# Rescheduling the expert-gather loop: per-quarter token reloads, early activation-table loads, and combine weights built after the next dot product

A Trainium2 kernel in raw Bass, reviewed for correctness before it was run.

## The reference

~~~python
import math
import jax, jax.numpy as jnp
from jax import lax
import numpy as np
D_MODEL = 1024
BATCH = 1
SEQ = 512
DEPTH = 1
DEC_BATCH = 8
DEC_SEQ = 16
PAST_LEN = 128
CHUNK = 64
N_HEADS = 8
HEAD_DIM = 64
V_DIM = 2 * HEAD_DIM
QK_WIDTH = N_HEADS * 2 * HEAD_DIM
ATTN_WIDTH = N_HEADS * V_DIM
ATTN_SCALE = HEAD_DIM ** -0.5
Q_BLOCK = 128
C_CONV = D_MODEL
CONV_K = 31
SPLITS = [QK_WIDTH, 2 * QK_WIDTH, 2 * QK_WIDTH + ATTN_WIDTH, 2 * QK_WIDTH + ATTN_WIDTH + 2 * C_CONV]
W_IN_COLS = SPLITS[-1] + 2 * D_MODEL
PEER_HEADS = 8
N_KEYS = 128
N_EXPERTS = N_KEYS * N_KEYS
PEER_TOPK = 16
D_KEY = 256
D_KEY_HALF = D_KEY // 2
PEER_BLOCK = 128
EPS = 1e-6
NEG_INF = -1e30
kernel_name = "chunk_causal_diffattn_conformer_peer"
def rms_norm(x, g):
    xf = x.astype(jnp.float32)
    y = xf * lax.rsqrt(jnp.mean(xf * xf, axis=-1, keepdims=True) + EPS)
    return (y * g.astype(jnp.float32)).astype(x.dtype)
def layer_norm(x, g, b):
    xf = x.astype(jnp.float32)
    mu = jnp.mean(xf, axis=-1, keepdims=True)
    xc = xf - mu
    y = xc * lax.rsqrt(jnp.mean(xc * xc, axis=-1, keepdims=True) + EPS)
    return (y * g.astype(jnp.float32) + b.astype(jnp.float32)).astype(x.dtype)
def diff_attend(q, k, v, lam, mask):
    s = jnp.einsum('bqhmd,bkhmd->bhmqk', q, k).astype(jnp.float32) * ATTN_SCALE
    if mask is not None:
        s = jnp.where(mask, s, NEG_INF)
    p = jax.nn.softmax(s, axis=-1)
    a = p[:, :, 0] - lam * p[:, :, 1]
    return jnp.einsum('bhqk,bkhe->bqhe', a, v.astype(jnp.float32))
def prompt_attention(q, k, v, lam):
    B, T = q.shape[0], q.shape[1]
    nb = T // Q_BLOCK
    qb = q.reshape(B, nb, Q_BLOCK, N_HEADS, 2, HEAD_DIM).transpose(1, 0, 2, 3, 4, 5)
    k_chunk = jnp.arange(T) // CHUNK
    def one(args):
        q_blk, i = args
        q_chunk = (i * Q_BLOCK + jnp.arange(Q_BLOCK)) // CHUNK
        mask = k_chunk[None, :] <= q_chunk[:, None]
        return diff_attend(q_blk, k, v, lam, mask)
    o = lax.map(one, (qb, jnp.arange(nb)))
    return o.transpose(1, 0, 2, 3, 4).reshape(B, T, N_HEADS, V_DIM)
def conv_branch(c, hist, w_dw, b_dw, g_cln, b_cln, w_conv_out):
    a, gate = jnp.split(c, 2, axis=-1)
    u = a * jax.nn.sigmoid(gate)
    full = jnp.concatenate([hist, u], axis=1)
    y = lax.conv_general_dilated(full, w_dw, window_strides=(1,), padding='VALID',
                                 dimension_numbers=('NWC', 'WIO', 'NWC'),
                                 feature_group_count=C_CONV) + b_dw
    y = jax.nn.silu(layer_norm(y, g_cln, b_cln))
    return y @ w_conv_out, full[:, -(CONV_K - 1):]
def peer(xn, w_pq, sub_keys, expert_u, expert_v):
    B, T, D = xn.shape
    n = B * T
    pad = (-n) % PEER_BLOCK
    xb = jnp.pad(xn.reshape(n, D), ((0, pad), (0, 0))).reshape(-1, PEER_BLOCK, D)
    def one(xt):
        q = (xt @ w_pq).reshape(PEER_BLOCK, PEER_HEADS, 2, D_KEY_HALF)
        s = jnp.einsum('thpd,hpkd->thpk', q, sub_keys).astype(jnp.float32)
        ts, ti = lax.top_k(s, PEER_TOPK)
        cand_s = (ts[:, :, 0, :, None] + ts[:, :, 1, None, :]).reshape(PEER_BLOCK, PEER_HEADS, PEER_TOPK * PEER_TOPK)
        cand_i = (ti[:, :, 0, :, None] * N_KEYS + ti[:, :, 1, None, :]).reshape(PEER_BLOCK, PEER_HEADS, PEER_TOPK * PEER_TOPK)
        best_s, best_j = lax.top_k(cand_s, PEER_TOPK)
        idx = jnp.take_along_axis(cand_i, best_j, axis=-1)
        g = jax.nn.softmax(best_s, axis=-1)
        u = expert_u[idx]
        act = jax.nn.gelu(jnp.einsum('thkd,td->thk', u, xt).astype(jnp.float32))
        w = (g * act).astype(xt.dtype)
        return jnp.einsum('thk,thkd->td', w, expert_v[idx])
    out = lax.map(one, xb).reshape(-1, D)[:n]
    return out.reshape(B, T, D)
def layer_forward(x, cache_k, cache_v, cache_conv, lambda_init,
                  g_mix, w_in, b_gate, g_qn, g_kn, lam_q1, lam_k1, lam_q2, lam_k2, g_sub,
                  w_attn_out, w_dw, b_dw, g_cln, b_cln, w_conv_out, w_out,
                  g_ffn, w_pq, sub_keys, expert_u, expert_v):
    B, T, _ = x.shape
    xn = rms_norm(x, g_mix)
    q, k, v, c, gt = jnp.split(xn @ w_in, SPLITS, axis=-1)
    q = rms_norm(q.reshape(B, T, N_HEADS, 2, HEAD_DIM), g_qn)
    k = rms_norm(k.reshape(B, T, N_HEADS, 2, HEAD_DIM), g_kn)
    v = v.reshape(B, T, N_HEADS, V_DIM)
    lam = (jnp.exp(jnp.sum(lam_q1.astype(jnp.float32) * lam_k1.astype(jnp.float32)))
           - jnp.exp(jnp.sum(lam_q2.astype(jnp.float32) * lam_k2.astype(jnp.float32)))
           + lambda_init)
    if cache_k is None:
        o = prompt_attention(q, k, v, lam)
        hist = jnp.zeros((B, CONV_K - 1, C_CONV), x.dtype)
    else:
        o = diff_attend(q, jnp.concatenate([cache_k, k], axis=1),
                        jnp.concatenate([cache_v, v], axis=1), lam, None)
        hist = cache_conv
    o = (rms_norm(o, g_sub) * (1.0 - lambda_init)).astype(x.dtype).reshape(B, T, ATTN_WIDTH)
    attn_out = o @ w_attn_out
    conv_out, conv_state = conv_branch(c, hist, w_dw, b_dw, g_cln, b_cln, w_conv_out)
    ga, gc = jnp.split(jax.nn.sigmoid((gt + b_gate).astype(jnp.float32)).astype(x.dtype), 2, axis=-1)
    h = x + (ga * attn_out + gc * conv_out) @ w_out
    y = h + peer(rms_norm(h, g_ffn), w_pq, sub_keys, expert_u, expert_v)
    return y, k, v, conv_state
def setup_inputs(seed: int = 0) -> dict:
    key = jax.random.key(seed)
    ks = jax.random.split(key, 32)
    f32 = jnp.float32
    def nrm(k, shape, scale):
        return jax.random.normal(k, shape, f32) * scale
    L = DEPTH
    return {
        "x_prompt": nrm(ks[0], (BATCH, SEQ, D_MODEL), 1.0),
        "x_sample": nrm(ks[1], (DEC_BATCH, DEC_SEQ, D_MODEL), 1.0),
        "cache_k": nrm(ks[2], (L, DEC_BATCH, PAST_LEN, N_HEADS, 2, HEAD_DIM), 1.0),
        "cache_v": nrm(ks[3], (L, DEC_BATCH, PAST_LEN, N_HEADS, V_DIM), 1.0),
        "cache_conv": nrm(ks[4], (L, DEC_BATCH, CONV_K - 1, C_CONV), 1.0),
        "g_mix": 1.0 + nrm(ks[5], (L, D_MODEL), 0.02),
        "w_in": nrm(ks[6], (L, D_MODEL, W_IN_COLS), D_MODEL ** -0.5),
        "b_gate": nrm(ks[7], (L, 2 * D_MODEL), 0.01),
        "g_qn": 1.0 + nrm(ks[8], (L, HEAD_DIM), 0.02),
        "g_kn": 1.0 + nrm(ks[9], (L, HEAD_DIM), 0.02),
        "lam_q1": nrm(ks[10], (L, HEAD_DIM), 0.1),
        "lam_k1": nrm(ks[11], (L, HEAD_DIM), 0.1),
        "lam_q2": nrm(ks[12], (L, HEAD_DIM), 0.1),
        "lam_k2": nrm(ks[13], (L, HEAD_DIM), 0.1),
        "g_sub": 1.0 + nrm(ks[14], (L, V_DIM), 0.02),
        "w_attn_out": nrm(ks[15], (L, ATTN_WIDTH, D_MODEL), ATTN_WIDTH ** -0.5),
        "w_dw": nrm(ks[16], (L, CONV_K, 1, C_CONV), CONV_K ** -0.5),
        "b_dw": nrm(ks[17], (L, C_CONV), 0.01),
        "g_cln": 1.0 + nrm(ks[18], (L, C_CONV), 0.02),
        "b_cln": nrm(ks[19], (L, C_CONV), 0.01),
        "w_conv_out": nrm(ks[20], (L, C_CONV, D_MODEL), C_CONV ** -0.5),
        "w_out": nrm(ks[21], (L, D_MODEL, D_MODEL), D_MODEL ** -0.5),
        "g_ffn": 1.0 + nrm(ks[22], (L, D_MODEL), 0.02),
        "w_pq": nrm(ks[23], (L, D_MODEL, PEER_HEADS * D_KEY), D_MODEL ** -0.5),
        "sub_keys": nrm(ks[24], (L, PEER_HEADS, 2, N_KEYS, D_KEY_HALF), D_KEY_HALF ** -0.5),
        "expert_u": nrm(ks[25], (L, N_EXPERTS, D_MODEL), D_MODEL ** -0.5),
        "expert_v": nrm(ks[26], (L, N_EXPERTS, D_MODEL), PEER_HEADS ** -0.5),
    }
def reference(x_prompt, x_sample, cache_k, cache_v, cache_conv,
              g_mix, w_in, b_gate, g_qn, g_kn, lam_q1, lam_k1, lam_q2, lam_k2, g_sub,
              w_attn_out, w_dw, b_dw, g_cln, b_cln, w_conv_out, w_out,
              g_ffn, w_pq, sub_keys, expert_u, expert_v):
    yp, ys = x_prompt, x_sample
    kp_l, vp_l, cp_l, ks_l, vs_l, cs_l = [], [], [], [], [], []
    for l in range(DEPTH):
        lambda_init = 0.8 - 0.6 * math.exp(-0.3 * l)
        w = (g_mix[l], w_in[l], b_gate[l], g_qn[l], g_kn[l], lam_q1[l], lam_k1[l],
             lam_q2[l], lam_k2[l], g_sub[l], w_attn_out[l], w_dw[l], b_dw[l], g_cln[l],
             b_cln[l], w_conv_out[l], w_out[l], g_ffn[l], w_pq[l], sub_keys[l],
             expert_u[l], expert_v[l])
        yp, kp, vp, cp = layer_forward(yp, None, None, None, lambda_init, *w)
        ys, kn, vn, cn = layer_forward(ys, cache_k[l], cache_v[l], cache_conv[l], lambda_init, *w)
        kp_l.append(kp); vp_l.append(vp); cp_l.append(cp)
        ks_l.append(kn); vs_l.append(vn); cs_l.append(cn)
    k_prompt = jnp.stack(kp_l)
    v_prompt = jnp.stack(vp_l)
    conv_prompt = jnp.stack(cp_l)
    k_sample = jnp.stack(ks_l)
    v_sample = jnp.stack(vs_l)
    conv_sample = jnp.stack(cs_l)
    return (yp, ys, k_prompt, v_prompt, conv_prompt, k_sample, v_sample, conv_sample)
_drawn_inputs = setup_inputs
def setup_inputs(seed=0):
    import zlib
    import numpy as np
    out = dict(_drawn_inputs(seed))
    spreads = {}
    factors = {'b_gate': 6.527,
     'g_qn': 3.113,
     'lam_q1': 132.067,
     'g_sub': 37.352,
     'b_dw': 3.855,
     'g_cln': 43.871,
     'b_cln': 83.431,
     'lam_q2': 28.728,
     'g_ffn': 16.35,
     'lam_k2': 8.0}
    for name, (base, spread) in spreads.items():
        noise = np.random.default_rng([zlib.crc32(name.encode()), seed]).standard_normal(out[name].shape)
        drawn = base * np.exp(spread * noise) if base else spread * noise
        out[name] = __import__('jax').numpy.asarray(drawn.astype(out[name].dtype))
    for name, factor in factors.items():
        out[name] = (out[name] * factor).astype(out[name].dtype)
    return out
~~~

## The kernel before

This version passed the check below.

Parts that the change does not touch are left out, as marked.

~~~python
import math
from contextlib import ExitStack
import concourse.bass as bass
from concourse import mybir
ALU = mybir.AluOpType
ACT = mybir.ActivationFunctionType
AX_X = mybir.AxisListType.X
F32 = mybir.dt.float32
U32 = mybir.dt.uint32
P = 128
D = 1024
DT = D // P
PROMPT = 512
TOK = 640
TILES = TOK // P
CHUNK = 64
HEADS = 8
DH = 64
STREAMS = 8
NEW = 16
PAST = 128
TAPS = 31
HIST = TAPS - 1
EPS = 1e-6
NEG = -1e30
SCALE = DH ** -0.5
LAMBDA_INIT = 0.8 - 0.6 * math.exp(-0.3 * 0)
PH = 8
TOPK = 16
NKEYS = 128
T_OF = (256, 256, STREAMS * NEW)
NT = (2, 2, 1)
FIRST_ROW = (0, 256, PROMPT)
FIRST_TILE = (0, 2, 4)
GROUPS = 3
LIVE = 2
DVE_TAPS = (14, 7, 7)
TAP_PARTS = 2
DIAGS = 16
GLU, QK, V, MERGE, OUT, PQ, BLOCKS = 0, 8, 16, 20, 36, 40, 48
W_RING = 3
SQUARES = 32
AUX = 27
ROOTS = 18
RZ = 19
GATHERS = TILES * PH * TOPK
PER_TILE = PH * TOPK
IDX_RING = 4
ROUTES = TILES * PH
C_GMIX, C_BGATE, C_BDW, C_GCLN, C_BCLN, C_GSUB, C_GQ, C_M, C_NM, C_EPS = 0, 8, 24, 32, 40, 48, 49, 51, 52, 53
C_I32, C_DW = 54, 86
COLS = C_DW + DT * TAPS
R_LAM, R_IOTA, R_GFFN = 0, 4 * DH, 4 * DH + TOPK
ROWS = R_GFFN
U_T = HIST + 256
U_S = HIST + NEW
# ... lines 57 to 65 left out
FIRST_CACHE = BLOCKS * LIVE + MERGE
LOADS = GROUPS * BLOCKS + STREAMS
# ... lines 68 to 73 left out
class Chain:
    def __init__(self, eng, sem):
        self.eng, self.sem, self.n = eng, sem, 0
    def did(self, instruction):
        self.n += 1
        instruction.then_inc(self.sem, 1)
    def settled(self):
        self.eng.wait_ge(self.sem, self.n)
    def restart(self):
        self.settled()
# ... lines 84 to 91 left out
class Weave:
# ... lines 93 to 96 left out
    def go_on(self):
        pieces = 0
        while True:
            if self.route < self.scored and pieces < 2 and self.i >= TOPK * (self.route - 2) + 3 * self.piece - 3:
                self.search(self.route, self.piece)
                self.piece += 1
                pieces += 1
                if self.piece == PIECES:
                    self.route, self.piece = self.route + 1, 0
            elif self.i < min(int(self.due), TOPK * self.route):
                if self.i == PER_TILE * (self.held + 1):
                    self.held += 1
                    self.due = self.i - HOLD
                else:
                    self.gather(self.i)
                    self.i += 1
            else:
                return
    def pay(self, cost):
        self.due += cost * GATHERS_PER_US
        self.go_on()
        self.due = min(self.due, self.i + 4.0)
    def close(self):
        while self.i < GATHERS:
            self.due = self.i + 1
            self.go_on()
GATHERS_PER_US = 0.40
HOLD = 5
COST_GLU = (7, 7, 5)
COST_CONV = (5, 5, 4)
COST_ATTEND = (5, 6, 6)
COST_ONORM = (1.5, 1.5, 1)
PIECES = 6
ATTEND_STEPS = (19, 19, 19)
class Front:
    def __init__(self):
        self.parts = {}
    def part(self, f):
        self.parts[f.__name__] = f
        return f
# ... lines 137 to 232 left out
H_AT = 124
# ... lines 234 to 238 left out
ITEMS = GATHERS + TILES
FIRST_SLOTS = 9
# ... lines 241 to 258 left out
SLOT, BEFORE, SLOTS = slot_plan()
def landed_in_slot(m):
    return 16 * sum(SLOT[k] == SLOT[m] for k in range(m + 1))
def encoder(nc, ctx, x, xT, wts, keys_d, cols_d, rows_d, consts_d, caches, hist, exp_uv,
            y_p, y_s, k_p, v_p, c_p, k_s, v_s, c_s):
    def sb(name, n):
        return ctx.enter_context(nc.sbuf_tensor(name, [P, n], F32))
    def sem(name):
        return ctx.enter_context(nc.semaphore(name))
# ... lines 268 to 277 left out
    psum = ctx.enter_context(nc.psum_tensor("psum", [P, 8, 512], F32))
    hx = nc.dram_tensor("hx", (TOK, 2 * D), F32).ap()
    scs = nc.dram_tensor("scs", (PH, P, TILES, 2 * NKEYS), F32).ap()
# ... lines 281 to 334 left out
    a_dot = [small[:, 64 + 4 * s:68 + 4 * s] for s in range(2)]
    a_act = [small[:, 72 + 4 * s:76 + 4 * s] for s in range(2)]
    w4 = small[:, 80:84]
    minus_lam, row_sign, gsub = lam[:, 4:5], lam[:, 5:6], lam[:, 7:8]
    col = lambda c: cols[:, c:c + 1]
    w_dw = cols[:, C_DW:C_DW + DT * TAPS].rearrange("p (c k) -> p c k", c=DT)
    eps = col(C_EPS)
    acc = psum[:, 0:2, :]
    bank = lambda n: psum[:, 2 + n % 3, :]
    aux = lambda a: psum[:, 5 + (0 if 1 <= a % AUX <= 8 else a % 2), :]
    conv_sum = psum[:, 6, :]
    s_lg, s_T = [psum[:, b, 0:256] for b in (4, 5)], [psum[:, b, 0:256] for b in (2, 3)]
    s_o = psum[:, 7, 256:320]
    p_lg = lambda u: psum[:, 2 + u % 3, :]
    p_T, p_o = psum[:, 5, :], psum[:, 7, 256:512]
    spread_ps = psum[:, 7, 0:32].rearrange("p (j k c) -> p j k c", j=4, k=2)
    keys_in, gffn_in, head_ready = sem("keys_in"), sem("gffn_in"), sem("head_ready")
    consts_in, hist_in, xT_in, x_in, xs_in = [sem(n) for n in ("consts_in", "hist_in", "xT_in", "x_in", "xs_in")]
    sc_stored, sc_landed = [[sem(f"{n}{s}") for s in range(2)] for n in ("sc_stored", "sc_landed")]
    w_landed = [sem(f"w_landed{s}") for s in range(W_RING)]
    uv_landed = [sem(f"uv_landed{s}") for s in range(SLOTS)]
    k_stored, v_stored, c_stored, y_stored = [sem(n) for n in ("k_stored", "v_stored", "c_stored", "y_stored")]
    hx_stored = [sem(f"hx_stored{n}") for n in range(TILES)]
    bd_zero, hist_zero, bd_ready, lam_sum, lam_exp, lam_ready = [sem(n) for n in (
        "bd_zero", "hist_zero", "bd_ready", "lam_sum", "lam_exp", "lam_ready")]
    blk_ps, blk_act, blk_dve = sem("blk_ps"), sem("blk_act"), sem("blk_dve")
    sq_ready, sq_used, aux_ps, aux_read, root_ready, rz_used = [sem(n) for n in ("sq_ready", "sq_used", "aux_ps", "aux_read", "root_ready", "rz_used")]
    xn_ready, gate_ready, tap, tail_kept, diag_made, diag_used, conv_ps, conv_added = [sem(n) for n in (
        "xn_ready", "gate_ready", "tap", "tail_kept", "diag_made", "diag_used", "conv_ps", "conv_added")]
    s_ps, s_max, s_exp, s_prob, s_pT, s_pTs, s_out, s_done = [sem("s_" + n) for n in (
        "logits", "max_ready", "exp_ready", "probs", "probsT_ps", "probsT", "out_ps", "out_done")]
    p_ps, p_max, p_exp, p_prob, p_pT, p_pTs, p_out, p_done, p_masked = [sem("p_" + n) for n in (
        "logits", "max_ready", "exp_ready", "probs", "probsT_ps", "probsT", "out_ps", "out_done", "masked")]
    s_masked = sem("s_masked")
    o_ready, y_cent, y_norm, y_ready, m_ready = [sem(n) for n in ("o_ready", "y_cent", "y_norm", "y_ready", "m_ready")]
    r_sq, r_ln, r_std, x2_ready, x2T_ps, x2T_done = [sem(n) for n in ("r_sq", "r_ln", "r_std", "x2_ready", "x2T_ps", "x2T_done")]
    sc_ready, best_ready, exp_ready, ig_ready, sp_ps, sp_done, idx_ready = [sem(n) for n in (
        "sc_ready", "best_ready", "gate_exp", "ig_ready", "sp_ps", "sp_done", "idx_ready")]
    dots, acted, diag_ready, v_used, y_done = [sem(n) for n in ("dots", "acted", "diag_ready", "v_used", "y_done")]
    dve_did = sem("dve_did")
    def tile_of(g, t):
        return FIRST_TILE[g] + t
    block = ctx.enter_context(nc.Block())
    @block.sync
    def _(sp):
        sp.dma_start(xn_r[:, 0:DT * T_OF[0]], xT[:, 0:DT * T_OF[0]]).then_inc(xT_in, 16)
        sp.dma_start(consts[:, :], consts_d).then_inc(consts_in, 16)
        sp.dma_start(cols[:, :], cols_d).then_inc(consts_in, 16)
        sp.dma_start(rows_t[:, :], rows_d[:, 0:ROWS]).then_inc(consts_in, 16)
        def load(at):
            slot, n = at % W_RING, block_at(at)
# ... lines 386 to 391 left out
        for at in range(W_RING, LOADS):
# ... lines 393 to 403 left out
            if b == 2:
                o = DT * sum(T_OF[:g])
                sp.dma_start(xn_r[:, 0:DT * T_OF[g]], xT[:, o:o + DT * T_OF[g]]).then_inc(xT_in, 16)
            if b == 2 and g == LIVE:
                sp.wait_ge(p_ps, 64)
                sp.wait_ge(k_stored, 16)
                sp.dma_start(us_r, hist).then_inc(hist_in, 16)
            if b == OUT + 2:
                sp.dma_start(h_t[g], x[FIRST_ROW[g]:FIRST_ROW[g] + T_OF[g], :].rearrange("(i p) n -> p i n", p=P)).then_inc(x_in, 16)
                sp.dma_start(gffn, rows_d[:, R_GFFN:R_GFFN + D]).then_inc(gffn_in, 16)
    @block.gpsimd
    def _(pool):
        nc.gpsimd.memset(u[:, :, 0:HIST], 0.0).then_inc(hist_zero, 1)
        def free(m):
            b = BEFORE[m]
            if b is not None:
# ... lines 420 to 422 left out
                else:
                    pool.wait_ge(v_used, (PER_TILE * tile + q - (q > H_AT)) // 4 + 1)
            elif SLOT[m] >= FIRST_SLOTS + 4:
                pool.wait_ge(blk_ps, GROUPS * BLOCKS)
# ... lines 427 to 432 left out
        for i in range(GATHERS):
# ... lines 434 to 436 left out
            if q == H_AT:
                m = h_item(tile)
                free(m)
                pool.wait_ge(hx_stored[tile], 32)
                pool.dma_start(uv[SLOT[m]][:, 0:D], hx[tile * P:(tile + 1) * P, 0:D]).then_inc(uv_landed[SLOT[m]], 16)
            k = PH * tile + h
            m = item_of(i)
# ... lines 444 to 454 left out
    def _(pe):
        front = Front()
        pe.wait_ge(consts_in, 48)
        def begin(n):
            pe.wait_ge(w_landed[position(n) % W_RING], landed_count(position(n)))
            if n >= 3:
                pe.wait_ge(blk_act if emptied_by_act((n - 3) % BLOCKS) else blk_dve, emptied(n - 3))
        def by_channel(n, g, part, rows_of, first=False):
            T = T_OF[g]
# ... lines 464 to 484 left out
        def aux_free(a):
            if 1 <= a % AUX <= 9:
                pe.wait_ge(aux_read, a)
            elif a >= 2:
                pe.wait_ge(aux_read, a - 1)
        def square_sum(a, s, n, weights):
            pe.wait_ge(sq_ready, s + 1)
            aux_free(a)
            nc.tensor.matmul(aux(a)[:, 0:n], weights, sq[s % 2][:, 0:n], start=True, stop=True).then_inc(aux_ps, 1)
        @front.part
        def norm(g):
# ... lines 496 to 520 left out
        def spread_read():
            pe.wait_ge(sp_done, in_7["spreads"])
            pe.wait_ge(idx_ready, in_7["spreads"])
        def output_read():
# ... lines 525 to 677 left out
        def scores(g, h):
            a = AUX * g + RZ + h
            T = T_OF[g]
# ... lines 681 to 701 left out
        def gather(i):
            if i % 4 != 1 or i < 4:
                return
            k = i // 4 - 1
            pe.wait_ge(diag_ready, k + 1)
            if k % 32 == 0 and k > 0:
                pe.wait_ge(y_done, k // 32)
            for s in range(2):
                for j in range(4):
                    last = nc.tensor.matmul(psum[32 * j:32 * j + 32, s, :], wst[k % 2][:, j, :], uv[SLOT[item_of(4 * k + j)]][:, D + s * 512:D + (s + 1) * 512],
                                            start=(k % 32 == 0), stop=(k % 32 == 31))
            last.then_inc(v_used, 1)
        @front.part
        def conv(g, j, part):
            T, M = T_OF[g], chunks(g)
            if j == 0 and part == 0:
                if g == LIVE:
                    pe.wait_ge(hist_in, 16)
                elif g == 0:
                    pe.wait_ge(hist_zero, 1)
# ... lines 722 to 732 left out
        walk(front, gather, search)
    @block.scalar
    def _(act):
        front = Front()
        act.wait_ge(lam_sum, 1)
        nc.scalar.activation(lam[:, 2:4], lam[:, 0:2], ACT.Exp).then_inc(lam_exp, 1)
        table = [None]
        def exp_and_log():
            if table[0] != "natural_log_exp_and_others":
                table[0] = "natural_log_exp_and_others"
                nc.scalar.preload_act_table_set(table[0])
        def own_table(name):
            table[0] = name
        def square(s, src, n):
            if s >= 2:
                before, r = divmod(s - 2, SQUARES)
                if r < 8:
                    act.wait_ge(sq_used, 16 * before + r + 1)
                elif r < 16:
                    act.wait_ge(aux_ps, AUX * before + 2 + r - 8)
                elif r < 24:
                    act.wait_ge(aux_ps, AUX * before + 11 + r - 16)
                else:
                    act.wait_ge(sq_used, 16 * before + 8 + r - 24 + 1)
            nc.scalar.activation(sq[s % 2][:, 0:n], src, ACT.Square).then_inc(sq_ready, 1)
        def root(g, i, n, scale):
            a, r = AUX * g + i, RZ * g + i
            act.wait_ge(aux_ps, a + 1)
            if r >= 2:
                act.wait_ge(rz_used, r - 1)
            exp_and_log()
            nc.scalar.activation(rz[r % 2][:, 0:n], aux(a)[:, 0:n], ACT.Ln, scale=scale, bias=eps).then_inc(aux_read, 1)
            act.wait_ge(aux_read, a + 1)
            nc.scalar.activation(rz[r % 2][:, 0:n], rz[r % 2][:, 0:n], ACT.Exp, scale=-0.5).then_inc(root_ready, 1)
        @front.part
        def norm(g):
            act.wait_ge(xT_in, 16 * (g + 1))
            for c in range(DT):
                square(SQUARES * g + c, xn[g][:, c, :], T_OF[g])
            root(g, 0, T_OF[g], 1.0 / D)
        @front.part
        def glu_out(g, j):
            n = block_number(g, GLU + j)
            T = T_OF[g]
            act.wait_ge(blk_ps, n + 1)
            if j >= 2:
                act.wait_ge(blk_dve, emptied(n - 2))
            own_table("sigmoid")
            nc.scalar.activation(sq[j % 2][:, 0:T], bank(n)[:, T:2 * T], ACT.Sigmoid).then_inc(gate_ready, 1)
        @front.part
        def qk_out(g, i):
            n = block_number(g, QK + i)
            T = T_OF[g]
            act.wait_ge(blk_ps, n + 1)
            if i < 2:
                act.wait_ge(blk_dve, emptied(block_number(g, GLU + 6 + i)))
            square(SQUARES * g + 8 + i, bank(n)[:, 0:2 * T], 2 * T)
            h = 2 * (i % 4)
            if i == 0 and g >= 1:
                for tile in range(FIRST_TILE[g]):
                    act.wait_ge(hx_stored[tile], 32)
            if i < 4:
                dst = q_o[g][:, h:h + 2, :]
# ... lines 796 to 804 left out
        def values_out(g, i):
            n = block_number(g, V + i)
            first = 2 * g
            if i == 0 and g == LIVE:
                act.wait_ge(hx_stored[3], 32)
            act.wait_ge(blk_ps, n + 1)
            if g == LIVE:
# ... lines 812 to 827 left out
                if g == LIVE:
                    act.wait_ge(blk_dve, emptied(block_number(g, GLU + 7)))
                    act.dma_start(c_s, us_r).then_inc(c_stored, 16)
            if i == 2 and g == LIVE:
                act.wait_ge(bd_zero, 1)
                act.wait_ge(head_ready, 8 * g + 4)
                for m in range(2):
                    part = slice(m * DH, (m + 1) * DH)
                    nc.scalar.activation(bd_r.rearrange("p (s h m q) -> p s h m q", s=STREAMS, h=HEADS, m=2)[part, :, :, m, :],
                                         q_o[g].rearrange("p h (s q) -> p s h q", s=STREAMS)[part], ACT.Copy).then_inc(bd_ready, 1)
        def attend_streams(k):
            if k < 16:
                act.wait_ge(s_max, k + 1)
                if k >= 4:
                    act.wait_ge(s_pT, k - 3)
                exp_and_log()
                nc.scalar.activation(sp_probs[k % 4], s_lg[k % 2], ACT.Exp, bias=s_nmx[k % 2], scale=SCALE, accum_out=s_den[k % 2]).then_inc(s_exp, 1)
            if k >= 3 and k < 19:
                n = k - 3
                s, half = divmod(n, 2)
                act.wait_ge(s_out, n + 1)
                if n == 0:
                    act.wait_ge(bd_ready, 2)
                nc.scalar.activation(q_o[LIVE][:, 4 * half:4 * half + 4, NEW * s:NEW * (s + 1)], s_o.rearrange("p (h q) -> p h q", h=4),
                                     ACT.Copy).then_inc(s_done, 1)
        def attend_prompt(g, k):
            base = 16 * g
            if k < 16:
                n = (2 * g + k % 2 + 1) * P
                act.wait_ge(p_max, base + k + 1)
                if k >= 2:
                    act.wait_ge(p_pT, base + k - 1)
                exp_and_log()
                for j in range(2):
                    nc.scalar.activation(probs[k % 2][:, j, 0:n], p_lg(2 * (base + k) + j)[:, 0:n], ACT.Exp,
                                         bias=nmx[k % 2][:, j:j + 1], scale=SCALE, accum_out=den[k % 2][:, j:j + 1]).then_inc(p_exp, 1)
            if 2 <= k < 18:
                c = k - 2
                n = (2 * g + c % 2 + 1) * P
                act.wait_ge(p_pT, base + c + 1)
                if c >= 2:
                    act.wait_ge(p_out, base + c - 1)
                nc.scalar.activation(diffT[c % 2][:, 0:n], p_T[:, 0:n], ACT.Copy).then_inc(p_pTs, 1)
            if k >= 4 and k % 2 == 0:
                h = (k - 4) // 2
# ... lines 873 to 897 left out
            if h < HEADS:
                square(SQUARES * g + 16 + h, q_o[g][:, h, :], T_OF[g])
            if h >= 1:
                root(g, 9 + h, T_OF[g], 1.0 / P)
        @front.part
        def lnsq(g):
            T = T_OF[g]
            for j in range(DT):
                act.wait_ge(y_cent, DT * g + j + 1)
                square(SQUARES * g + 24 + j, y[g][:, j, :], T)
            root(g, 18, T, 1.0 / D)
            for j in range(DT):
                act.wait_ge(y_norm, DT * g + j + 1)
                own_table("silu")
                nc.scalar.activation(y[g][:, j, :], y[g][:, j, :], ACT.Silu, bias=col(C_BCLN + j), scale=col(C_GCLN + j)).then_inc(y_ready, 1)
        @front.part
        def gates_out(g, j):
            n = block_number(g, MERGE + 2 * j)
            T = T_OF[g]
            act.wait_ge(blk_ps, n + 1)
            if j >= 2:
                act.wait_ge(blk_dve, emptied(n - 3))
            own_table("sigmoid")
            nc.scalar.activation(sq[j % 2][:, 0:T], bank(n)[:, 0:T], ACT.Sigmoid, bias=col(C_BGATE + j))
            nc.scalar.activation(sq[j % 2][:, T:2 * T], bank(n)[:, T:2 * T], ACT.Sigmoid, bias=col(C_BGATE + DT + j)).then_inc(blk_act, 1)
        @front.part
        def rows(g):
            act.wait_ge(blk_dve, emptied(block_number(g, OUT + 3)))
            for t in range(NT[g]):
                n = tile_of(g, t)
                if n >= 1:
                    act.wait_ge(r_std, n)
                nc.scalar.activation(x2[g][:, t, :], h_t[g][:, t, :], ACT.Square, accum_out=ss).then_inc(r_sq, 1)
                act.wait_ge(r_sq, n + 1)
                if n >= 1:
                    act.wait_ge(x2_ready, n)
                exp_and_log()
                nc.scalar.activation(hstd, ss, ACT.Ln, scale=1.0 / D, bias=eps).then_inc(r_ln, 1)
                act.wait_ge(r_ln, n + 1)
                nc.scalar.activation(rstd, hstd, ACT.Exp, scale=-0.5).then_inc(r_std, 1)
                act.dma_start(hx[n * P:(n + 1) * P, 0:D], h_t[g][:, t, :]).then_inc(hx_stored[n], 16)
                act.wait_ge(x2_ready, n + 1)
                act.dma_start(hx[n * P:(n + 1) * P, D:2 * D], x2[g][:, t, :]).then_inc(hx_stored[n], 16)
                act.wait_ge(x2T_ps, n + 1)
                for c in range(2):
                    last = nc.scalar.activation(xn[g][:, 4 * c:4 * c + 4, t * P:(t + 1) * P], psum[:, 5 + c, :].rearrange("p (c t) -> p c t", c=4), ACT.Copy)
                last.then_inc(x2T_done, 1)
        @front.part
        def query_out(g, h):
            n = block_number(g, PQ + h)
            T = T_OF[g]
            act.wait_ge(blk_ps, n + 1)
            if h >= 2:
                act.wait_ge(aux_ps, AUX * g + RZ + h - 1)
            nc.scalar.activation(qs[h % 2][:, 0:2 * T], bank(n)[:, 0:2 * T], ACT.Copy).then_inc(blk_act, 1)
        @front.part
        def scores_out(g, h):
            a = AUX * g + RZ + h
            n = 8 * g + h
            act.wait_ge(aux_ps, a + 1)
# ... lines 958 to 961 left out
            act.sem_inc(aux_read, 1)
            act.dma_start(scs[h, :, FIRST_TILE[g]:FIRST_TILE[g] + NT[g], :], sc_out[h % 2][:, 0:NT[g] * 256].rearrange("p (t k) -> p t k", t=NT[g])
                          ).then_inc(sc_stored[n % 2], 16)
        def search(n, piece):
            tile, h = divmod(n, PH)
            if piece == 0:
                stored = 8 * (tile // 2) + h
                act.wait_ge(sc_stored[stored % 2], 16 * (stored // 2 + 1))
                if n >= 2:
                    act.wait_ge(best_ready, n - 1)
                act.dma_start(sc[n % 2].rearrange("p m k -> p (m k)"), scs[h, :, tile, :]).then_inc(sc_landed[n % 2], 16)
            elif piece == 3:
                act.wait_ge(best_ready, n + 1)
                exp_and_log()
                nc.scalar.activation(ex, bs, ACT.Exp, bias=nb, accum_out=esum).then_inc(exp_ready, 1)
        def gather(i):
            tile, q = divmod(i, PER_TILE)
            if i % 4 == 0 and i > 0:
                k = i // 4 - 1
                act.wait_ge(dots, 4 * k + 4)
                if k >= 2:
                    act.wait_ge(diag_ready, k - 1)
                own_table("gelu")
                nc.scalar.activation(a_act[k % 2], a_dot[k % 2], ACT.Gelu_apprx_tanh).then_inc(acted, 1)
            if q == 0 and tile < TILES:
                act.wait_ge(hx_stored[tile], 32)
                if tile >= 1:
                    act.wait_ge(dots, PER_TILE * tile)
                for a in range(4):
                    act.dma_start(xs[32 * a:32 * a + 32, :, :], hx[tile * P:(tile + 1) * P, D:2 * D].rearrange("(j t) n -> t j n", j=4)).then_inc(xs_in, 16)
            if (q == 7 and tile >= 1) or i == GATHERS + 1:
                act.wait_ge(y_done, tile)
                act.dma_start(y_s if tile == TILES else y_p[(tile - 1) * P:tile * P, :], uv[SLOT[h_item(tile - 1)]][:, 0:D]).then_inc(y_stored, 16)
        @front.part
        def diags(g, j, part):
            if j == 0 and part == 0:
                act.wait_ge(head_ready, 8 * (g + 1))
                act.wait_ge(aux_ps, AUX * g + 9)
            M = chunks(g)
            for m in range(M * part // TAP_PARTS, M * (part + 1) // TAP_PARTS):
                k = DVE_TAPS[g] + m
                d = diags_before(g) + chunks(g) * j + m
# ... lines 1004 to 1013 left out
    def _(dve):
        front = Front()
        steps = Chain(dve, dve_did)
        did, settled = steps.did, steps.settled
        dve.wait_ge(consts_in, 48)
        for k in range(2):
            did(nc.vector.tensor_tensor(lam_tmp[:, k * DH:(k + 1) * DH], rows_t[:, 2 * k * DH:(2 * k + 1) * DH],
                                        rows_t[:, (2 * k + 1) * DH:(2 * k + 2) * DH], ALU.mult))
        did(nc.vector.tensor_scalar(gsub, col(C_GSUB), 1.0 - LAMBDA_INIT, None, ALU.mult))
        settled()
        nc.vector.tensor_reduce(lam[:, 0:2], lam_tmp.rearrange("p (k d) -> p k d", k=2), AX_X, ALU.add).then_inc(lam_sum, 1)
# ... lines 1025 to 1034 left out
        def norm(g):
            T = T_OF[g]
# ... lines 1037 to 1047 left out
        def glu_out(g, j):
            n = block_number(g, GLU + j)
            T = T_OF[g]
            if j == 0 and g == LIVE:
                dve.wait_ge(hist_in, 16)
            if j == 0 and g == 0:
                dve.wait_ge(hist_zero, 1)
# ... lines 1055 to 1057 left out
            if g == LIVE:
                nc.vector.tensor_tensor(u_s[:, j, :, HIST:], bank(n)[:, 0:T].rearrange("p (s t) -> p s t", s=STREAMS),
                                        sq[j % 2][:, 0:T].rearrange("p (s t) -> p s t", s=STREAMS), ALU.mult).then_inc(blk_dve, 1)
            else:
                nc.vector.tensor_tensor(u[:, j, HIST:], bank(n)[:, 0:T], sq[j % 2][:, 0:T], ALU.mult).then_inc(blk_dve, 1)
        @front.part
        def heads(g, i):
            T = T_OF[g]
# ... lines 1066 to 1071 left out
            else:
                dst = kT[:, h:h + 2, g * T:(g + 1) * T]
            nc.vector.tensor_tensor(dst, dst, r, ALU.mult).then_inc(head_ready, 1)
            dve.wait_ge(head_ready, 8 * g + i + 1)
            dve.sem_inc(rz_used, 1)
# ... lines 1077 to 1084 left out
        def conv(g, j, part):
            T = T_OF[g]
# ... lines 1087 to 1092 left out
            for k in range(DVE_TAPS[g] * part // TAP_PARTS, DVE_TAPS[g] * (part + 1) // TAP_PARTS):
                src = u_s[:, j, :, k:k + NEW] if g == LIVE else u[:, j, k:k + T]
                w = w_dw[:, j, k:k + 1]
                if k == 0:
                    nc.vector.tensor_scalar(dst, src, w, col(C_BDW + j), ALU.mult, ALU.add).then_inc(tap, 1)
                else:
                    dve.wait_ge(tap, taps_before(g) + DVE_TAPS[g] * j + k)
                    nc.vector.scalar_tensor_tensor(dst, src, w, dst, ALU.mult, ALU.add).then_inc(tap, 1)
            if j == DT - 1 and part == TAP_PARTS - 1 and g == 0:
                nc.vector.tensor_copy(tails, u[:, :, 256:256 + HIST]).then_inc(tail_kept, 1)
        def attend_streams(k):
# ... lines 1104 to 1110 left out
            if 1 <= k <= 16:
# ... lines 1112 to 1116 left out
                settled()
                nc.vector.tensor_scalar(sp_probs[n % 4], sp_probs[n % 4], s_rden[n % 2][:, 1:2], None, ALU.mult).then_inc(s_prob, 1)
            if k < 16:
                s = k // 2
# ... lines 1121 to 1129 left out
                settled()
                nc.vector.tensor_scalar(s_nmx[k % 2], s_mx[k % 2], -SCALE, None, ALU.mult).then_inc(s_max, 1)
        def attend_prompt(g, k):
            base = 16 * g
            if 1 <= k <= 16:
# ... lines 1135 to 1141 left out
                nc.vector.scalar_tensor_tensor(probs[c % 2][:, 0, 0:n], probs[c % 2][:, 0, 0:n], rden[c % 2][:, 0:1], probs[c % 2][:, 1, 0:n],
                                               ALU.mult, ALU.add).then_inc(p_prob, 1)
            if k < 16:
                n = (2 * g + k % 2 + 1) * P
# ... lines 1146 to 1153 left out
                settled()
                nc.vector.tensor_scalar(nmx[k % 2], mx[k % 2], -SCALE, None, ALU.mult).then_inc(p_max, 1)
        @front.part
        def attend(g, k):
# ... lines 1158 to 1173 left out
        def onorm(g, h):
            if h >= 1:
                n = HEADS * g + h
                r = root(g, 9 + h)
                nc.vector.scalar_tensor_tensor(q_o[g][:, h - 1, :], q_o[g][:, h - 1, :], gsub, r[:, 0:T_OF[g]], ALU.mult, ALU.mult).then_inc(o_ready, 1)
                dve.wait_ge(o_ready, n)
                dve.sem_inc(rz_used, 1)
        @front.part
        def lnsq(g):
            T = T_OF[g]
            r = root(g, 18)
            for j in range(DT):
                nc.vector.tensor_tensor(y[g][:, j, :], y[g][:, j, :], r[:, 0:T], ALU.mult).then_inc(y_norm, 1)
            dve.wait_ge(y_norm, DT * (g + 1))
            dve.sem_inc(rz_used, 1)
            steps.restart()
        @front.part
        def merge_out(g, j):
            n = block_number(g, MERGE + 2 * j + 1)
            T = T_OF[g]
# ... lines 1194 to 1199 left out
            both = rz[j % 2]
            nc.vector.tensor_tensor(both[:, 0:2 * T], bank(n)[:, 0:2 * T], sq[j % 2][:, 0:2 * T], ALU.mult).then_inc(blk_dve, 1)
            dve.wait_ge(blk_dve, emptied(n))
            nc.vector.tensor_tensor(m_of[g][:, j, :], both[:, 0:T], both[:, T:2 * T], ALU.add).then_inc(m_ready, 1)
        @front.part
        def out_out(g, i):
            n = block_number(g, OUT + i)
            if i == 0:
                dve.wait_ge(x_in, 16 * (g + 1))
                dve.wait_ge(m_ready, DT * (g + 1))
            part = slice(i * 256, (i + 1) * 256)
# ... lines 1211 to 1214 left out
        def rows(g):
            for t in range(NT[g]):
                n = tile_of(g, t)
                dve.wait_ge(r_std, n + 1)
                dve.wait_ge(gffn_in, 16 * (g + 1))
                nc.vector.scalar_tensor_tensor(x2[g][:, t, :], h_t[g][:, t, :], rstd, gffn, ALU.mult, ALU.mult).then_inc(x2_ready, 1)
        def search(n, piece):
            s = sc[n % 2]
# ... lines 1223 to 1243 left out
            elif piece == 3:
# ... lines 1245 to 1247 left out
                did(nc.vector.tensor_scalar(nb, bs[:, 0:1], -1.0, None, ALU.mult))
                settled()
                nc.vector.max(bs[:, 8:16], cand2).then_inc(best_ready, 1)
                dve.wait_ge(best_ready, n + 1)
                did(nc.vector.max_index(bj[:, 8:16], bs[:, 8:16], cand2))
            elif piece == 4:
                settled()
                did(nc.vector.tensor_scalar(ab[0], bj, 4, None, ALU.logical_shift_right))
                did(nc.vector.tensor_scalar(ab[1], bj, TOPK - 1, None, ALU.bitwise_and))
                settled()
                for k in range(2):
                    did(nc.vector.tensor_tensor(eq[k], ab[k][:, :, None].to_broadcast([P, TOPK, TOPK]),
                                                iota16[:, None, :].to_broadcast([P, TOPK, TOPK]), ALU.is_equal))
                settled()
                for k in range(2):
                    did(nc.vector.tensor_tensor(eq[k], eq[k], ti[:, k:k + 1, :].to_broadcast([P, TOPK, TOPK]), ALU.mult))
                settled()
                for k in range(2):
                    did(nc.vector.tensor_reduce(ij[k], eq[k], AX_X, ALU.add))
                dve.wait_ge(exp_ready, n + 1)
                did(nc.vector.reciprocal(er, esum))
                settled()
                if n >= 4:
                    dve.wait_ge(sp_ps, n - 3)
                did(nc.vector.tensor_scalar(ig[n % 4][:, 16:32], ex, er, None, ALU.mult))
                did(nc.vector.scalar_tensor_tensor(ig[n % 4][:, 0:16], ij[0], float(NKEYS), ij[1], ALU.mult, ALU.add))
                settled()
                dve.sem_inc(ig_ready, 1)
            elif piece == 5:
                dve.wait_ge(sp_ps, n + 1)
                nc.vector.tensor_copy(res[n % IDX_RING], spread_ps[:, :, 1, :]).then_inc(sp_done, 1)
                nc.vector.tensor_copy(idx[n % IDX_RING].rearrange("p (j c) -> p j c", j=4), spread_ps[:, :, 0, :]).then_inc(idx_ready, 1)
        def gather(i):
            tile, q = divmod(i, PER_TILE)
            if i % 4 == 0 and i > 0:
                k = i // 4 - 1
                n = k // 4
                dve.wait_ge(acted, k + 1)
                dve.wait_ge(sp_done, n + 1)
                did(nc.vector.tensor_tensor(w4, a_act[k % 2], res[n % IDX_RING][:, :, k % 4], ALU.mult))
                settled()
                if k >= 2:
                    dve.wait_ge(v_used, k - 1)
                nc.vector.tensor_tensor(wst[k % 2], cols[:, None, C_I32:C_I32 + 32].to_broadcast([P, 4, 32]), w4[:, :, None].to_broadcast([P, 4, 32]),
                                        ALU.mult).then_inc(diag_ready, 1)
            if (q == 5 and tile >= 1) or i == GATHERS + 1:
                m = h_item(tile - 1)
                dve.wait_ge(v_used, 32 * tile)
                dve.wait_ge(uv_landed[SLOT[m]], landed_in_slot(m))
                both = uv[SLOT[m]][:, 0:D].rearrange("p (s n) -> p s n", s=2)
                nc.vector.tensor_tensor(both, both, acc, ALU.add).then_inc(y_done, 1)
            if i >= GATHERS:
                return
            if q == 0:
                dve.wait_ge(xs_in, 64 * (tile + 1))
            k, j = divmod(i, 4)
            if k >= 2 and j == 0:
                dve.wait_ge(acted, k - 1)
            m = item_of(i)
            dve.wait_ge(uv_landed[SLOT[m]], landed_in_slot(m))
            row = uv[SLOT[m]][:, 0:D]
            nc.vector.tensor_tensor_reduce(row, row, xs[:, j, :], 1.0, 0.0, ALU.mult, ALU.add, a_dot[k % 2][:, j:j + 1]).then_inc(dots, 1)
        walk(front, gather, search)
def program(nc, *args):
    with ExitStack() as ctx:
        encoder(nc, ctx, *args)
def lay_out(inp):
    import numpy as np
    c = np.ascontiguousarray
    f = np.float32
    x = np.concatenate([inp["x_prompt"].reshape(PROMPT, D), inp["x_sample"].reshape(STREAMS * NEW, D)])
    by_column = lambda a: a.reshape(-1, P).T
    m = (np.arange(P) // NEW % 2).astype(f)[:, None]
    i32 = (np.arange(P)[:, None] % 32 == np.arange(32)[None, :]).astype(f)
    twice = lambda a: np.concatenate([a, a])[:, None]
    cols = np.concatenate([by_column(inp[n][0]) for n in ("g_mix", "b_gate", "b_dw", "g_cln", "b_cln", "g_sub")]
                          + [twice(inp["g_qn"][0]), twice(inp["g_kn"][0]), m, 1 - m, np.full((P, 1), EPS, f), i32,
                             inp["w_dw"][0].reshape(TAPS, DT, P).transpose(2, 1, 0).reshape(P, DT * TAPS)], axis=1)
# ... lines 1326 to 1350 left out
def kernel(**inputs):
# ... lines 1352 to 1356 left out
    args = [nc.dram_tensor(n, a.shape, mybir.dt.from_np(a.dtype), kind="ExternalInput").ap() for n, a in arrays.items()]
    shapes = [(PROMPT, D), (STREAMS * NEW, D), (P, HEADS * PROMPT), (PROMPT, D), (P, DT * HIST), (P, HEADS * STREAMS * NEW), (STREAMS * NEW, D),
              (P, DT * STREAMS * U_S)]
    outs = [nc.dram_tensor(f"out_{i}_dram", s, F32, kind="ExternalOutput").ap() for i, s in enumerate(shapes)]
# ... lines 1361 to 1370 left out
~~~

## The change

The change aims to take waiting out of the expert-gather pipeline. The token tile `xs` is reloaded in four pieces, each with its own semaphore, as soon as the last dot product that reads that piece is done. Activation tables are requested by set name before the semaphore waits, so that the load overlaps the wait. On the vector engine, the combine weights of one group of four experts are built after the first dot product of the next group, which gives the gelu time to finish, and `HOLD` drops from 5 to 3.

~~~diff
--- before.py
+++ after.py
@@ -120,9 +120,9 @@
         while self.i < GATHERS:
             self.due = self.i + 1
             self.go_on()
 GATHERS_PER_US = 0.40
-HOLD = 5
+HOLD = 3
 COST_GLU = (7, 7, 5)
 COST_CONV = (5, 5, 4)
 COST_ATTEND = (5, 6, 6)
 COST_ONORM = (1.5, 1.5, 1)
@@ -348,9 +348,10 @@
     p_lg = lambda u: psum[:, 2 + u % 3, :]
     p_T, p_o = psum[:, 5, :], psum[:, 7, 256:512]
     spread_ps = psum[:, 7, 0:32].rearrange("p (j k c) -> p j k c", j=4, k=2)
     keys_in, gffn_in, head_ready = sem("keys_in"), sem("gffn_in"), sem("head_ready")
-    consts_in, hist_in, xT_in, x_in, xs_in = [sem(n) for n in ("consts_in", "hist_in", "xT_in", "x_in", "xs_in")]
+    consts_in, hist_in, xT_in, x_in = [sem(n) for n in ("consts_in", "hist_in", "xT_in", "x_in")]
+    xs_in = [sem(f"xs_in{j}") for j in range(4)]
     sc_stored, sc_landed = [[sem(f"{n}{s}") for s in range(2)] for n in ("sc_stored", "sc_landed")]
     w_landed = [sem(f"w_landed{s}") for s in range(W_RING)]
     uv_landed = [sem(f"uv_landed{s}") for s in range(SLOTS)]
     k_stored, v_stored, c_stored, y_stored = [sem(n) for n in ("k_stored", "v_stored", "c_stored", "y_stored")]
@@ -741,9 +742,11 @@
             if table[0] != "natural_log_exp_and_others":
                 table[0] = "natural_log_exp_and_others"
                 nc.scalar.preload_act_table_set(table[0])
         def own_table(name):
-            table[0] = name
+            if table[0] != name:
+                table[0] = name
+                nc.scalar.preload_act_table_set(name)
         def square(s, src, n):
             if s >= 2:
                 before, r = divmod(s - 2, SQUARES)
                 if r < 8:
@@ -756,12 +759,12 @@
                     act.wait_ge(sq_used, 16 * before + 8 + r - 24 + 1)
             nc.scalar.activation(sq[s % 2][:, 0:n], src, ACT.Square).then_inc(sq_ready, 1)
         def root(g, i, n, scale):
             a, r = AUX * g + i, RZ * g + i
+            exp_and_log()
             act.wait_ge(aux_ps, a + 1)
             if r >= 2:
                 act.wait_ge(rz_used, r - 1)
-            exp_and_log()
             nc.scalar.activation(rz[r % 2][:, 0:n], aux(a)[:, 0:n], ACT.Ln, scale=scale, bias=eps).then_inc(aux_read, 1)
             act.wait_ge(aux_read, a + 1)
             nc.scalar.activation(rz[r % 2][:, 0:n], rz[r % 2][:, 0:n], ACT.Exp, scale=-0.5).then_inc(root_ready, 1)
         @front.part
@@ -773,12 +776,12 @@
         @front.part
         def glu_out(g, j):
             n = block_number(g, GLU + j)
             T = T_OF[g]
+            own_table("sigmoid_and_others")
             act.wait_ge(blk_ps, n + 1)
             if j >= 2:
                 act.wait_ge(blk_dve, emptied(n - 2))
-            own_table("sigmoid")
             nc.scalar.activation(sq[j % 2][:, 0:T], bank(n)[:, T:2 * T], ACT.Sigmoid).then_inc(gate_ready, 1)
         @front.part
         def qk_out(g, i):
             n = block_number(g, QK + i)
@@ -836,12 +839,12 @@
                     nc.scalar.activation(bd_r.rearrange("p (s h m q) -> p s h m q", s=STREAMS, h=HEADS, m=2)[part, :, :, m, :],
                                          q_o[g].rearrange("p h (s q) -> p s h q", s=STREAMS)[part], ACT.Copy).then_inc(bd_ready, 1)
         def attend_streams(k):
             if k < 16:
+                exp_and_log()
                 act.wait_ge(s_max, k + 1)
                 if k >= 4:
                     act.wait_ge(s_pT, k - 3)
-                exp_and_log()
                 nc.scalar.activation(sp_probs[k % 4], s_lg[k % 2], ACT.Exp, bias=s_nmx[k % 2], scale=SCALE, accum_out=s_den[k % 2]).then_inc(s_exp, 1)
             if k >= 3 and k < 19:
                 n = k - 3
                 s, half = divmod(n, 2)
@@ -853,12 +856,12 @@
         def attend_prompt(g, k):
             base = 16 * g
             if k < 16:
                 n = (2 * g + k % 2 + 1) * P
+                exp_and_log()
                 act.wait_ge(p_max, base + k + 1)
                 if k >= 2:
                     act.wait_ge(p_pT, base + k - 1)
-                exp_and_log()
                 for j in range(2):
                     nc.scalar.activation(probs[k % 2][:, j, 0:n], p_lg(2 * (base + k) + j)[:, 0:n], ACT.Exp,
                                          bias=nmx[k % 2][:, j:j + 1], scale=SCALE, accum_out=den[k % 2][:, j:j + 1]).then_inc(p_exp, 1)
             if 2 <= k < 18:
@@ -906,19 +909,19 @@
                 act.wait_ge(y_cent, DT * g + j + 1)
                 square(SQUARES * g + 24 + j, y[g][:, j, :], T)
             root(g, 18, T, 1.0 / D)
             for j in range(DT):
+                own_table("silu_and_others")
                 act.wait_ge(y_norm, DT * g + j + 1)
-                own_table("silu")
                 nc.scalar.activation(y[g][:, j, :], y[g][:, j, :], ACT.Silu, bias=col(C_BCLN + j), scale=col(C_GCLN + j)).then_inc(y_ready, 1)
         @front.part
         def gates_out(g, j):
             n = block_number(g, MERGE + 2 * j)
             T = T_OF[g]
+            own_table("sigmoid_and_others")
             act.wait_ge(blk_ps, n + 1)
             if j >= 2:
                 act.wait_ge(blk_dve, emptied(n - 3))
-            own_table("sigmoid")
             nc.scalar.activation(sq[j % 2][:, 0:T], bank(n)[:, 0:T], ACT.Sigmoid, bias=col(C_BGATE + j))
             nc.scalar.activation(sq[j % 2][:, T:2 * T], bank(n)[:, T:2 * T], ACT.Sigmoid, bias=col(C_BGATE + DT + j)).then_inc(blk_act, 1)
         @front.part
         def rows(g):
@@ -941,8 +944,9 @@
                 act.wait_ge(x2T_ps, n + 1)
                 for c in range(2):
                     last = nc.scalar.activation(xn[g][:, 4 * c:4 * c + 4, t * P:(t + 1) * P], psum[:, 5 + c, :].rearrange("p (c t) -> p c t", c=4), ACT.Copy)
                 last.then_inc(x2T_done, 1)
+                stored[0] += 1
         @front.part
         def query_out(g, h):
             n = block_number(g, PQ + h)
             T = T_OF[g]
@@ -970,26 +974,34 @@
                 if n >= 2:
                     act.wait_ge(best_ready, n - 1)
                 act.dma_start(sc[n % 2].rearrange("p m k -> p (m k)"), scs[h, :, tile, :]).then_inc(sc_landed[n % 2], 16)
             elif piece == 3:
+                exp_and_log()
                 act.wait_ge(best_ready, n + 1)
-                exp_and_log()
                 nc.scalar.activation(ex, bs, ACT.Exp, bias=nb, accum_out=esum).then_inc(exp_ready, 1)
+        stored, loaded = [0], [0]
+        def reload(pieces):
+            while loaded[0] < pieces:
+                tile, j = divmod(loaded[0], 4)
+                act.wait_ge(hx_stored[tile], 32)
+                if tile >= 1:
+                    act.wait_ge(dots, PER_TILE * (tile - 1) + H_AT + j + 1)
+                for a in range(4):
+                    act.dma_start(xs[32 * a:32 * a + 32, j, :], hx[tile * P + 32 * j:tile * P + 32 * j + 32, D:2 * D]).then_inc(xs_in[j], 16)
+                loaded[0] += 1
         def gather(i):
             tile, q = divmod(i, PER_TILE)
             if i % 4 == 0 and i > 0:
                 k = i // 4 - 1
+                own_table("gelu_apprx_tanh_and_others")
                 act.wait_ge(dots, 4 * k + 4)
                 if k >= 2:
                     act.wait_ge(diag_ready, k - 1)
-                own_table("gelu")
                 nc.scalar.activation(a_act[k % 2], a_dot[k % 2], ACT.Gelu_apprx_tanh).then_inc(acted, 1)
+            if q > H_AT and tile + 1 < stored[0]:
+                reload(4 * (tile + 1) + q - H_AT)
             if q == 0 and tile < TILES:
-                act.wait_ge(hx_stored[tile], 32)
-                if tile >= 1:
-                    act.wait_ge(dots, PER_TILE * tile)
-                for a in range(4):
-                    act.dma_start(xs[32 * a:32 * a + 32, :, :], hx[tile * P:(tile + 1) * P, D:2 * D].rearrange("(j t) n -> t j n", j=4)).then_inc(xs_in, 16)
+                reload(4 * (tile + 1))
             if (q == 7 and tile >= 1) or i == GATHERS + 1:
                 act.wait_ge(y_done, tile)
                 act.dma_start(y_s if tile == TILES else y_p[(tile - 1) * P:tile * P, :], uv[SLOT[h_item(tile - 1)]][:, 0:D]).then_inc(y_stored, 16)
         @front.part
@@ -1276,38 +1288,39 @@
             elif piece == 5:
                 dve.wait_ge(sp_ps, n + 1)
                 nc.vector.tensor_copy(res[n % IDX_RING], spread_ps[:, :, 1, :]).then_inc(sp_done, 1)
                 nc.vector.tensor_copy(idx[n % IDX_RING].rearrange("p (j c) -> p j c", j=4), spread_ps[:, :, 0, :]).then_inc(idx_ready, 1)
+        def weights(k):
+            n = k // 4
+            dve.wait_ge(acted, k + 1)
+            dve.wait_ge(sp_done, n + 1)
+            did(nc.vector.tensor_tensor(w4, a_act[k % 2], res[n % IDX_RING][:, :, k % 4], ALU.mult))
+            settled()
+            if k >= 2:
+                dve.wait_ge(v_used, k - 1)
+            nc.vector.tensor_tensor(wst[k % 2], cols[:, None, C_I32:C_I32 + 32].to_broadcast([P, 4, 32]), w4[:, :, None].to_broadcast([P, 4, 32]),
+                                    ALU.mult).then_inc(diag_ready, 1)
         def gather(i):
             tile, q = divmod(i, PER_TILE)
-            if i % 4 == 0 and i > 0:
-                k = i // 4 - 1
-                n = k // 4
-                dve.wait_ge(acted, k + 1)
-                dve.wait_ge(sp_done, n + 1)
-                did(nc.vector.tensor_tensor(w4, a_act[k % 2], res[n % IDX_RING][:, :, k % 4], ALU.mult))
-                settled()
-                if k >= 2:
-                    dve.wait_ge(v_used, k - 1)
-                nc.vector.tensor_tensor(wst[k % 2], cols[:, None, C_I32:C_I32 + 32].to_broadcast([P, 4, 32]), w4[:, :, None].to_broadcast([P, 4, 32]),
-                                        ALU.mult).then_inc(diag_ready, 1)
             if (q == 5 and tile >= 1) or i == GATHERS + 1:
                 m = h_item(tile - 1)
                 dve.wait_ge(v_used, 32 * tile)
                 dve.wait_ge(uv_landed[SLOT[m]], landed_in_slot(m))
                 both = uv[SLOT[m]][:, 0:D].rearrange("p (s n) -> p s n", s=2)
                 nc.vector.tensor_tensor(both, both, acc, ALU.add).then_inc(y_done, 1)
             if i >= GATHERS:
                 return
-            if q == 0:
-                dve.wait_ge(xs_in, 64 * (tile + 1))
             k, j = divmod(i, 4)
+            if q < 4:
+                dve.wait_ge(xs_in[j], 64 * (tile + 1))
             if k >= 2 and j == 0:
                 dve.wait_ge(acted, k - 1)
             m = item_of(i)
             dve.wait_ge(uv_landed[SLOT[m]], landed_in_slot(m))
             row = uv[SLOT[m]][:, 0:D]
             nc.vector.tensor_tensor_reduce(row, row, xs[:, j, :], 1.0, 0.0, ALU.mult, ALU.add, a_dot[k % 2][:, j:j + 1]).then_inc(dots, 1)
+            if j == 0 and k >= 1:
+                weights(k - 1)
         walk(front, gather, search)
 def program(nc, *args):
     with ExitStack() as ctx:
         encoder(nc, ctx, *args)
~~~

## The check

The check is the build for the chip, then a run in the instruction-level simulator with its race detector on. The run must end, and the outputs must be finite and agree with the reference within bounds. The ways it can end:

A. it passes
B. a data race: two accesses to the same memory (SBUF, PSUM or DRAM) that nothing orders, a PSUM bank conflict among them
C. a semaphore race: a wait that different increments can meet, or an increment or clear that is not ordered with a wait and can change what the wait sees
D. deadlock or hang: instructions wait on each other for ever, whether the build finds the cycle, the simulator stops, or the run times out
E. NaN or inf turns up in an output or on the way
F. wrong values: finite, but they differ from the reference by more than the check allows
G. a read of memory that was never written or still holds another tile's data, or an access out of bounds
H. the build refuses the kernel: no space, an operand or instruction that the hardware rules do not allow, or a check of the builder such as low-precision accumulation
I. the chip stops the program with an error

## The review, before the run

Sizes: `GATHERS = TILES * PH * TOPK` = 5·8·16 = 640, `PER_TILE` = 128, so there are 160 groups of four, k = 0..159. The tail conditions `i == GATHERS + 1` show that `gather` is also called with i = 640 and 641 to drain the pipeline.

**Least trusted place: the move of `weights` on the vector engine.**
- Before, the weights block stood at the top of `gather`, under `if i % 4 == 0 and i > 0`, ahead of `if i >= GATHERS: return`. It ran for i = 4, 8, …, 640, giving k = 0..159 and 160 increments of `diag_ready`.
- Now `if j == 0 and k >= 1: weights(k - 1)` is the last statement, after that return. It runs for i = 4, …, 636, giving `weights(0)` to `weights(158)` and 159 increments.
- At i = 640, q is 0 and i is not `GATHERS + 1`, so the call returns having done nothing. No other visible line builds group 159.

Consumers on the last trips:
- Scalar, i = 640: k = 159 waits `dots` ≥ 640. All 640 dots are issued, so the last gelu runs and `acted` reaches 160. Nothing uses it.
- Tensor, i = 641: `i % 4 == 1`, k = 159, `pe.wait_ge(diag_ready, k + 1)` needs 160. The count stops at 159.
- Vector, i = 641: tile = 5, `dve.wait_ge(v_used, 32 * tile)` needs 160. `v_used` stops at 159, because the tensor engine is blocked.
- Scalar, i = 641: `act.wait_ge(y_done, tile)` needs 5 and gets 4.

The three engines stop there and the last tile of `y_s` is never stored. Earlier tile ends survive: `weights(32t - 1)` runs at i = 128t, the tensor engine uses it at 128t + 1, and the vector engine reads `acc` at 128t + 5.

**Mid-stream order of dot before weights.** Dot 4(k+1) now precedes `weights(k)`, so its slot must not depend on group k. With nine initial slots, one of them possibly held by an h row, the slot's previous item is about eight back, in group k−1. `weights(k-1)` was issued four calls earlier. No cycle is visible, though `slot_plan` is hidden.

**`a_dot`, `a_act`, `wst`, `w4`.** Dot 4k still waits `acted` ≥ k−1 before it reuses `a_dot[k % 2]`. The gelu waits `diag_ready` ≥ k−1 before it rewrites `a_act`. `wst[k % 2]` waits `v_used` ≥ k−1. `w4` is settled before it is read. All are unchanged and safe.

**`xs` in quarters.** Piece j of tile t waits `dots` ≥ 128(t−1) + 124 + j + 1. That is the completion of dot q = 124 + j, the last reader of `xs[:, j, :]`, since 124 % 4 = 0. The reader waits `xs_in[j]` ≥ 64(t+1) at q < 4, and four loads of 16 make 64. Dot 124 + j follows that wait, so the next tile's increments cannot mix with it. The DMA page of the Trainium skill allows only the full count to be trusted, and the full count is what is waited on.

**`hx`.** Each reload waits `hx_stored[tile]` ≥ 32, covering both stores. `tile + 1 < stored[0]` prevents an early reload before the scalar engine has issued those stores. `stored` inside `search` is a separate local. Row layout matches: `32 * j + t` is the old `(j t)` order.

**Table sets.** The code now names `sigmoid_and_others`, `silu_and_others` and `gelu_apprx_tanh_and_others`. The Trainium skill's ScalarE activation LUTs page names the first set and mentions the approximate-tanh gelu as a separate set. The exact spelling of the other two cannot be checked here, so a small build risk remains. Square and Copy are assumed to be filler in every set.

**`HOLD`.** It changes the static interleaving that the tensor, scalar and vector engines walk alike, and the waits are by count. There is a small risk of a new cycle, with the same outcome class.

Numerics and shapes are otherwise unchanged.

A 2%, B 2%, C 1%, D 90%, E 0.5%, F 1%, G 0.5%, H 2.5%, I 0.5%.

Forecast: D.

## The result

The version deadlocked.

~~~text
DeadlockException: Deadlock detected!
simulate(): machine quiescent with 37 timeline(s) still parked — deadlock:
  core 0 I-10349: parked on DeviceAcquire { device: Engine { engine: PE, component: WAIT_STAGE }, role: OTHER, parts: DeviceParts { mask: 65535, mode: 0 } }
  core 0 I-10349: parked on SemWait { wait: SyncWait { sync_type: semaphore, id: 204, ant_name: Some("diag_ready"), wait_mode: sem_ge_imm, wait_value: Some(160), wait_reg: None }, receive_overhead_ns: 29 }
  core 0 I-10350: parked on DeviceAcquire { device: Engine { engine: PE, component: WAIT_STAGE }, role: OTHER, parts: DeviceParts { mask: 65535, mode: 0 } }
  core 0 I-10351: parked on DeviceAcquire { device: Engine { engine: PE, component: WAIT_STAGE }, role: OTHER, parts: DeviceParts { mask: 65535, mode: 0 } }
  core 0 I-10352: parked on DeviceAcquire { device: Engine { engine: PE, component: WAIT_STAGE }, role: OTHER, parts: DeviceParts { mask: 65535, mode: 0 } }
  core 0 I-10353: parked on DeviceAcquire { device: Engine { engine: PE, component: WAIT_STAGE }, role: OTHER, parts: DeviceParts { mask: 65535, mode: 0 } }
  core 0 I-10354: parked on DeviceAcquire { device: Engine { engine: PE, component: WAIT_STAGE }, role: OTHER, parts: DeviceParts { mask: 65535, mode: 0 } }
  core 0 I-10355: parked on DeviceAcquire { device: Engine { engine: PE, component: WAIT_STAGE }, role: OTHER, parts: DeviceParts { mask: 65535, mode: 0 } }
  core 0 I-10356: parked on DeviceAcquire { device: Engine { engine: PE, component: WAIT_STAGE }, role: OTHER, parts: DeviceParts { mask: 65535, mode: 0 } }
  core 0 I-13806: parked on SemWait { wait: SyncWait { sync_type: semaphore, id: 206, ant_name: Some("y_done"), wait_mode: sem_ge_imm, wait_value: Some(5), wait_reg: None }, receive_overhead_ns: 4 }
  core 0 I-20038: parked on SemWait { wait: SyncWait { sync_type: semaphore, id: 205, ant_name: Some("v_used"), wait_mode: sem_ge_imm, wait_value: Some(160), wait_reg: None }, receive_overhead_ns: 11 }
  core 0 I-20041: parked on SemWait { wait: SyncWait { sync_type: semaphore, id: 137, ant_name: Some("y_stored"), wait_mode: sem_ge_imm, wait_value: Some(80), wait_reg: None }, receive_overhead_ns: 8 }
  core 0 I-20052: parked on SemWait { wait: SyncWait { sync_type: semaphore, id: 97, ant_name: Some("barrier_Pool_Activation_PE_DVE_SP_release"), wait_mode: sem_ge_imm, wait_value: Some(1), wait_reg: None }, receive_overhead_ns: 0 }
[cut]
~~~

## The repair

A later version passed the same check. Against the failing version:

~~~diff
--- before.py
+++ after.py
@@ -1301,18 +1301,20 @@
                                     ALU.mult).then_inc(diag_ready, 1)
         def gather(i):
             tile, q = divmod(i, PER_TILE)
             if (q == 5 and tile >= 1) or i == GATHERS + 1:
                 m = h_item(tile - 1)
                 dve.wait_ge(v_used, 32 * tile)
                 dve.wait_ge(uv_landed[SLOT[m]], landed_in_slot(m))
                 both = uv[SLOT[m]][:, 0:D].rearrange("p (s n) -> p s n", s=2)
                 nc.vector.tensor_tensor(both, both, acc, ALU.add).then_inc(y_done, 1)
+            if i == GATHERS:
+                weights(GATHERS // 4 - 1)
             if i >= GATHERS:
                 return
             k, j = divmod(i, 4)
             if q < 4:
                 dve.wait_ge(xs_in[j], 64 * (tile + 1))
             if k >= 2 and j == 0:
                 dve.wait_ge(acted, k - 1)
             m = item_of(i)
             dve.wait_ge(uv_landed[SLOT[m]], landed_in_slot(m))
~~~

## Why

**The fault.** The change moved the combine-weight block on the vector engine from the top of `gather` to its last statement. There it reads `if j == 0 and k >= 1:` followed by `weights(k - 1)`. That statement stands behind `if i >= GATHERS:` and its `return`.

**The count.** `GATHERS` is 5·8·16 = 640, so there are 160 groups of four, numbered 0 to 159.
- Before the change, the block ran for i = 4, 8, …, 640 and built groups 0 to 159. That gave 160 increments of `diag_ready`.
- After the change, it runs for i = 4, …, 636 and builds groups 0 to 158. That gives 159 increments.
- The drain call i = 640 used to build group 159. Its q is 0 and i is not `GATHERS + 1`, so it now reaches the return having issued nothing.

**How the message comes about.** The parked waits match the drain call i = 641, where tile = 5 and q = 1.
- Tensor engine: k = 641 // 4 − 1 = 159, so `pe.wait_ge(diag_ready, k + 1)` asks for 160. In program order this wait precedes the group's matmuls and their `last.then_inc(v_used, 1)`, so `v_used` stays at 159. The tool shows PE parked on `diag_ready` at 160.
- Vector engine: `dve.wait_ge(v_used, 32 * tile)` asks for 160, and it precedes the add that increments `y_done`. The tool shows `v_used` at 160.
- Scalar engine: `act.wait_ge(y_done, tile)` asks for 5, and it precedes the final output DMA. The tool shows `y_done` at 5.
- The wait for `y_stored` at 80 fits five output stores of 16, the fifth being the one behind `y_done`. The line that issues this wait is not printed. The barrier wait stands further downstream.

This is not a cycle made by bad ordering. The increment that PE needs is nowhere in the vector stream, so no schedule could supply it.

**The repair.** The two added lines, `if i == GATHERS:` and `weights(GATHERS // 4 - 1)`, stand before the return and build group 159 at i = 640.
- Its inputs are available there. The scalar engine's call at 640 waits `dots` for 640, all of which are issued, and brings `acted` to 160. `weights(159)` otherwise needs `sp_done` at 40 and `v_used` at 158.
- The vector engine issues it one call before its own wait for `v_used` at 160.
- `diag_ready` reaches 160, PE finishes the last group, and the three waits clear in turn.

This is a cure. It restores both the missing increment and the work the increment stands for. Lowering PE's wait on `diag_ready` to 159 instead would have let it weight the last four experts of each token of the last tile with the weights of group 157, which `wst[1]` still holds (not run).

The printed repair contains nothing else. The quarter reloads of `xs`, the named table sets, the earlier table requests and `HOLD = 3` are kept in the passing version, so they neither caused the deadlock nor broke that check.

**Not settled.** `walk` is left out, so the calls at 640 and 641 are inferred from the tail conditions and from the wait values 160 and 5.

## On a chip

The fault would hang a chip as well, because the 160th increment of `diag_ready` is in no engine's instruction stream. This rests on the code and on the Trainium skill's page on debugging hangs, which gives an unsatisfiable set of semaphore waits as a cause of kernel hangs; no chip run is shown.

## The review in hindsight

The review forecast D and named the cause. The deciding step was counting the moved call at both ends of its range: "It runs for i = 4, …, 636, giving `weights(0)` to `weights(158)` and 159 increments." It then carried the shortfall through the consumers, and all three values it derived (`diag_ready` 160, `v_used` 160, `y_done` 5) appear in the tool's output.

Its closing of the tile ends was useful too: `weights(32t - 1)` at 128t still comes before the tensor engine's use at 128t + 1, so the earlier tile ends still get their weights.

One phrase is loose. "The last tile of `y_s`" should be all of `y_s`, since that output has 128 rows, a single tile, and is stored only when `tile == TILES`. The slot argument ("about eight back") was an estimate and not a count, but nothing in the forecast hung on it. The doubts it kept about the set names and `HOLD` are answered by the repaired version, which keeps both and passes.

## What to carry to other kernels

When a step of a software pipeline is moved later in the loop body, check which early returns it now stands behind, and write down its first and last trip before and after the move. A step that trails the loop by one trip, as this one did both before and after the move, must still be reached on the drain trip. Compare the total increments of its semaphore with the largest value any engine waits for, here 159 against 160. A missing last step can leave every earlier trip intact, so checking the middle of the loop does not reveal it.
